# A change to a kernel

A Trainium2 kernel in raw Bass. Each change is traced through the code before it is run; then its result is given, and at the end why.

## The inputs

From the reference program:

~~~python
D_MODEL = 1024
BATCH = 1
SEQ = 512
DEPTH = 2
MEM_LEN = 256
N_MIXERS = 2
N_A = (DEPTH + N_MIXERS - 1) // N_MIXERS
N_B = DEPTH // N_MIXERS
ROPE_THETA = 10000.0
NORM_EPS = 1e-6
DA_HEADS = D_MODEL // 128
DA_QK_DIM = 64
DA_V_DIM = 2 * DA_QK_DIM
DA_Q_BLOCK = 128
DB_PAIRS = ((128, 1), (512, 4), (2048, 16))
DB_SLOTS = 8
DB_HEAD_DIM = 128
DB_Q_BLOCK = 64
XA_HEADS = 4
XA_HEAD_DIM = D_MODEL // XA_HEADS
D_FF = 4 * D_MODEL
kernel_name = 'hybrid_diff_dilated_encoder'
_drawn_inputs = setup_inputs
def setup_inputs(seed: int = 0) -> dict:
    key = jax.random.key(seed)
    ks = jax.random.split(key, 24)
    def gain(k, shape):
        return 1.0 + 0.05 * jax.random.normal(k, shape, jnp.float32)
    def weight(k, shape, fan_in):
        return jax.random.normal(k, shape, jnp.float32) * (fan_in ** -0.5)
    D = D_MODEL
    da_w = DA_HEADS * DA_V_DIM
    db_w = len(DB_PAIRS) * DB_SLOTS * DB_HEAD_DIM
    xa_w = XA_HEADS * XA_HEAD_DIM
    x = jax.random.normal(ks[0], (BATCH, SEQ, D), jnp.float32)
    mem = jax.random.normal(ks[1], (BATCH, MEM_LEN, D), jnp.float32)
    positions = (jnp.arange(SEQ, dtype=jnp.int32)[None, :]
                 + jax.random.randint(ks[2], (BATCH, 1), 0, 1024, dtype=jnp.int32))
    return {
        'x': x,
        'mem': mem,
        'positions': positions,
        'mix_pre_g': gain(ks[3], (DEPTH, D)),
        'mix_post_g': gain(ks[4], (DEPTH, D)),
        'da_w_qkv': weight(ks[5], (N_A, D, 3 * da_w), D),
        'da_lambda': 0.1 * jax.random.normal(ks[6], (N_A, 4, DA_QK_DIM), jnp.float32),
        'da_subln_g': gain(ks[7], (N_A, DA_V_DIM)),
        'da_w_o': weight(ks[8], (N_A, da_w, D), da_w),
        'db_w_qkv': weight(ks[9], (N_B, D, 3 * db_w), D),
        'db_w_o': weight(ks[10], (N_B, DB_SLOTS * DB_HEAD_DIM, D), DB_SLOTS * DB_HEAD_DIM),
        'xa_pre_g': gain(ks[11], (DEPTH, D)),
        'mem_g': gain(ks[12], (DEPTH, D)),
        'xa_wq': weight(ks[13], (DEPTH, D, xa_w), D),
        'xa_wkv': weight(ks[14], (DEPTH, D, 2 * xa_w), D),
        'xa_wo': weight(ks[15], (DEPTH, xa_w, D), xa_w),
        'xa_post_g': gain(ks[16], (DEPTH, D)),
        'ffn_pre_g': gain(ks[17], (DEPTH, D)),
        'w_up': weight(ks[18], (DEPTH, D, D_FF), D),
        'w_down': weight(ks[19], (DEPTH, D_FF, D), D_FF),
        'ffn_post_g': gain(ks[20], (DEPTH, D)),
    }
def setup_inputs(seed=0):
    import zlib
    import numpy as np
    out = dict(_drawn_inputs(seed))
    spreads = {}
    factors = {}
    for name, (base, spread) in spreads.items():
        noise = np.random.default_rng([zlib.crc32(name.encode()), seed]).standard_normal(out[name].shape)
        drawn = base * np.exp(spread * noise) if base else spread * noise
        out[name] = __import__('jax').numpy.asarray(drawn.astype(out[name].dtype))
    for name, factor in factors.items():
        out[name] = (out[name] * factor).astype(out[name].dtype)
    return out
~~~

## The kernel

This version passes the check below. Parts that the changes do not touch are left out, as marked.

~~~python
import math
from contextlib import ExitStack
import numpy as np
import concourse.bass as bass
from concourse import mybir
D = 1024
S = 512
MEM = 256
P = 128
KT = D // P
NB = 512
EPS = 1e-6
THETA = 10000.0
DA_HEADS, DA_DQ = 8, 64
LAMBDA_INIT = 0.8 - 0.6 * math.exp(-0.3 * 0)
GROUPS, DB_DH = 3, 128
HALF = 4
DIL = 4
RADIUS = 64
XA_HEADS, XA_DH = 4, 256
XB = XA_DH // P
# ... lines 22 to 35 left out
    parts, rest = [], 2 * math.pi
# ... lines 37 to 48 left out
UNITS, TOTAL_UNITS = numbered(
    ["qkv0", "o0", "kv0", "xq0", "xo0", "ff0", "qkv1a", "qkv1b", "o1", "kv1", "xq1", "xo1", "ff1"],
    [6, 2, 4, 2, 2, 4 * CHUNKS, 3 * GROUPS, 3 * GROUPS, 2, 4, 2, 2, 4 * CHUNKS])
SPLIT_NAMES = ["pre0", "o0", "mem0", "xpre0", "xo0", "fpre0", "ff0", "pre1", "o1", "mem1", "xpre1", "xo1",
               "fpre1", "ff1"]
SPLITS, _ = numbered(SPLIT_NAMES, [KT * CHUNKS if n.startswith("ff") else KT for n in SPLIT_NAMES])
STAGED_NAMES = [n for n in SPLIT_NAMES if n not in ("o0", "xo0", "o1", "xo1")]
STAGED, _ = numbered(STAGED_NAMES, [KT * CHUNKS if n.startswith("ff") else KT for n in STAGED_NAMES])
STAT_NAMES = ["pre0", "mem0", "mix0", "xpre0", "xa0", "fpre0", "ff0",
              "pre1", "mem1", "mix1", "xpre1", "xa1", "fpre1", "ff1"]
STATS, _ = numbered(STAT_NAMES, [1] * len(STAT_NAMES))
STAT_BEFORE = {"pre0": UNITS["qkv0"] + 1, "ff0": UNITS["qkv1a"], "pre1": UNITS["qkv1a"] + 1, "ff1": TOTAL_UNITS}
# ... lines 61 to 71 left out
POOLED = {n: 4 if n[:2] in ("mi", "xa", "ff") else KT for n in STAT_NAMES}
def summed(name, k=None):
    before = sum(POOLED[n] - 1 for n in STAT_NAMES[:STATS[name]])
# ... lines 75 to 77 left out
def banks_out(u, m, ii=0, nb=4):
    return ii * 4 + (4 * (u // 2) + (m + 1) * (4 // nb))
def residue(ap, r):
    return ap.rearrange("p (l r) -> p r l", r=DIL)[:, r]
def build(nc, x, mem, positions, gains, consts, lam, subln_g, da_w_qkv, da_w_o, db_w_qkv, db_w_o,
# ... lines 83 to 86 left out
    AX = mybir.AxisListType
    def tiles(w):
        return w.rearrange("(r a p) (n c) -> r n p a c", a=2, p=P, c=NB)
    with ExitStack() as ctx:
        def sb(name, shape, dt=f32, scope=ctx):
            return scope.enter_context(nc.sbuf_tensor(name, shape, dt))
        def sem(name):
            return ctx.enter_context(nc.semaphore(name))
        x_sb = sb("x_sb", [P, KT, S])
        y_sb = sb("y_sb", [P, KT, S])
        act_hi = sb("act_hi", [P, KT, S], f32r)
        act_lo = sb("act_lo", [P, KT, S], f32r)
# ... lines 99 to 105 left out
        stage = sb("stage", [P, 2, S])
        half = sb("half", [P, 2, S])
# ... lines 108 to 113 left out
        ones = sb("ones", [P, P])
        ident = sb("ident", [P, P])
        phase4 = sb("phase4", [P, DIL])
        eps = sb("eps", [P, 1])
        rstd_cols = sb("rstd_cols", [P, 2 * DIL])
        small = sb("small", [P, 2, 8])
# ... lines 120 to 132 left out
            v0 = sb("v0", [P, S // P, D], scope=scope)
# ... lines 134 to 136 left out
            v1 = sb("v1", [P, GROUPS, S // P, HALF * P], scope=scope)
        with ExitStack() as scope:
            xq = sb("xq", [P, KT, S], scope=scope)
            xk = sb("xk", [P, KT, MEM], scope=scope)
            xv = sb("xv", [P, MEM // P, D], scope=scope)
# ... lines 142 to 144 left out
            mem_sq = sb("mem_sq", [P, KT, MEM], scope=scope)
# ... lines 146 to 149 left out
        ps = ctx.enter_context(nc.psum_tensor("ps", [P, 8, NB], f32))
# ... lines 151 to 155 left out
        bank_out = [sem("bank_out0"), sem("bank_out1")]
        hi_ready = sem("hi_ready")
        lo_ready = sem("lo_ready")
# ... lines 159 to 168 left out
        rope_done = sem("rope_done")
        sub_sq = sem("sub_sq")
        sub_stat = sem("sub_stat")
        sub_ln = sem("sub_ln")
# ... lines 173 to 187 left out
        lam_sums = sem("lam_sums")
# ... lines 189 to 199 stand in the diff
                self.scores = sem(name + "_scores")
                self.taken = sem(name + "_taken")
# ... lines 202 to 223 stand in the diff
            return gain[:, n, k:k + 1]
        def wait_added(engine, post, k):
            by_dve, count = additions(post, k)
            engine.wait_ge(x_ready_dve if by_dve else x_ready, count)
# ... lines 228 to 373 left out
        def _(act):
            def heads_of(g, ii=0):
                act.wait_ge(raw_loaded[g % 4], ii * 32 + 16 * (g // 4 + 1))
                if g >= 2:
                    v, j = divmod(g - 2, 4)
                    if j < 3:
                        act.wait_ge(pair_used, ii * 6 + (3 * v + j + 1))
                    else:
# ... lines 382 to 388 stand in the diff
                    if between:
                        between(j)
                for m in range(5):
                    if m == 0 and u + 1 < TOTAL_UNITS:
                        heads_of(4 * u + 4, ii)
                    if m == 0 and tables_of is not None:
# ... lines 395 to 405 stand in the diff
                    if squares_at is not None:
# ... lines 407 to 413 stand in the diff
                nc.scalar.activation(rstd[:, 0:width], ps[:, stat_bank(name), 0:width], ACT.Ln,
                                     bias=eps[:, 0:1], scale=1.0 / D).then_inc(ln_done, 1)
                act.wait_ge(ln_done, n + 1)
                nc.scalar.activation(rstd[:, 0:width], rstd[:, 0:width], ACT.Exp,
                                     scale=-0.5).then_inc(rstd_ready, 1)
# ... lines 419 to 438 left out
            def sines(layer):
# ... lines 440 to 442 left out
                nc.scalar.activation(sin_sb[:, 0, :], source[:, 2, :], ACT.Sin, scale=cst[:, s:s + 1]).then_inc(tables, 1)
# ... lines 444 to 451 stand in the diff
                            act.wait_ge(a.turned, t - a.lag)
                        exp(a, t)
                    if a.lag <= t < a.n + a.lag:
                        n = t - a.lag
                        act.wait_ge(a.turned, n + 1)
                        if n >= 2:
                            act.wait_ge(a.weighed, n - 1)
                        nc.scalar.activation(a.p[:, n % 2, 0:a.blocks * P], a.turned_all(n),
                                             ACT.Copy).then_inc(a.pT, 1)
                    for after, event in events:
                        h, off = divmod(t - after, a.steps)
                        if off == 0 and 1 <= h <= a.heads:
                            event(a, h - 1)
            def exp_diff(a, t):
                for c in range(2):
                    nc.scalar.activation(a.e[:, t % (a.lag + 1), c * S:(c + 1) * S], ps[:, a.score_bank(t) + c, :], ACT.Exp,
# ... lines 468 to 474 stand in the diff
                w = a.blocks * P
                nc.scalar.activation(a.e[:, t % 3, 0:w], a.e[:, t % 3, 0:w], ACT.Exp,
                                     bias=small[:, t % 2, 2:3], scale=-1.0,
                                     accum_out=small[:, t % 2, 4:5]).then_inc(a.exps, 1)
            def by_token(ap):
                return ap.rearrange("p (l r) -> p r l", r=DIL)
            def by_column(ap):
# ... lines 482 to 492 stand in the diff
                    if h == 0:
                        act.wait_ge(att_l[0].o_out, k + 1)
                        nc.scalar.activation(act_hi[:, k, :], y_sb[:, k, :], ACT.Copy).then_inc(hi_ready, 1)
                return event
            def diff_out(a, h):
# ... lines 498 to 510 stand in the diff
                                     scale=-0.5).then_inc(sub_rstd, 1)
            def diff_head(a, h):
                act.wait_ge(sub_y, h + 1)
                nc.scalar.activation(act_hi[:, h, :], y_sb[:, h, :], ACT.Copy).then_inc(hi_ready, 1)
# ... lines 515 to 521 stand in the diff
                renew("pre0", k, lambda k: act.wait_ge(x_loaded[k // 2], 16))
# ... lines 523 to 527 left out
            nc.scalar.activation(lam_w[:, 2:4], lam_w[:, 0:2], ACT.Exp).then_inc(lam_exp, 1)
            for n in range(1, 4):
                unit(u + n)
# ... lines 531 to 538 stand in the diff
                        u = UNITS["qkv1a" if h == 0 else "qkv1b"]
                        unit(u, lambda m: root("pre1") if m == 0 and h == 0 else None,
                             done=3 if h == 0 else 2)
# ... lines 542 to 545 left out
                        u += 2 * GROUPS
                        if h == 0:
# ... lines 548 to 559 stand in the diff
                        act.wait_ge(mem_loaded, 16 * (layer + 1))
                        for k in range(KT):
                            nc.scalar.activation(mem_sq[:, k, :], mem_sb[:, k, :], ACT.Square).then_inc(sq_ready, 1)
# ... lines 563 to 571 left out
                for n in range(4):
                    def between(j, n=n):
                        renew(f"xpre{layer}", PLAN[4 * n + j][1], post_norm(3 * layer))
                    if n < 2:
                        copies(u + n, lambda m, n=n: xv[:, m, n * NB:(n + 1) * NB], nb=2, between=between)
                    else:
# ... lines 578 to 585 stand in the diff
                root(f"xa{layer}")
                boundary(f"fpre{layer}", 3 * layer + 1, UNITS[f"ff{layer}"])
# ... lines 588 to 620 left out
        def _(dve):
            steps = 0
            def step(ins):
# ... lines 624 to 626 left out
                dve.wait_ge(dve_step, steps)
            def rests_of(g, ii=0):
# ... lines 629 to 635 stand in the diff
                    if between:
                        between(j)
# ... lines 638 to 643 stand in the diff
                        rests_of(4 * u + 6, ii)
                    if bank and m < 4:
                        bank(m)
                    if between and m in (1, 3):
                        between(2 + m // 2)
# ... lines 649 to 663 left out
            def rest(name, k, dst_lo, hi, source):
                dve.wait_ge(hi_ready, SPLITS[name] + k + 1)
                nc.vector.tensor_tensor(dst_lo, source, hi.bitcast(f32), ALU.subtract).then_inc(lo_ready, 1)
# ... lines 667 to 750 left out
            def reduced_angles(layer):
# ... lines 752 to 754 left out
                nc.vector.tensor_scalar(r, angle, 3.1415925, -3.1415925, ALU.min, ALU.max).then_inc(angles, 1)
# ... lines 756 to 769 stand in the diff
                    if 1 <= t <= a.n:
                        probs(a, t - 1, mid)
                    for after, event in events:
# ... lines 773 to 784 stand in the diff
                w, b = a.blocks * P, a.score_bank(t)
                nc.vector.tensor_tensor_reduce(
                    out=a.e[:, t % 3, 0:w], in0=ps[:, b:b + 2, :].rearrange("p b c -> p (b c)")[:, 0:w],
                    in1=mask[:, t % DIL, :], scale=-DB_DH ** -0.5, scalar=3.0e38, op0=ALU.add, op1=ALU.min,
                    accum_out=small[:, t % 2, 2:3]).then_inc(a.taken, 1)
# ... lines 790 to 838 left out
            for n in range(4):
                dst = q0 if n < 2 else k0
                rope_banks(u + n, lambda m, dst=dst, n=n: dst[:, 4 * (n % 2) + m:4 * (n % 2) + m + 1, :],
# ... lines 842 to 864 stand in the diff
                        rest("o1", k, act_lo[:, k, :], act_hi[:, k, :], y_sb[:, k, :])
                return event
            for layer in range(2):
                if layer == 1:
                    for h in range(2):
# ... lines 870 to 878 left out
                        with dve.Fori(0, GROUPS - 1) as g:
# ... lines 880 to 892 stand in the diff
                    if j == 0:
                        dve.wait_ge(rstd_ready, STATS[f"mem{layer}"] + 1)
# ... lines 895 to 901 left out
                def planned(at):
                    i, k = PLAN[at]
                    renew(3 * layer, layer, "mix_post_g", i, f"xpre{layer}", layer, "xa_pre_g", k)
                for n in range(4):
# ... lines 906 to 911 stand in the diff
                            dve.wait_ge(rstd_ready, STATS[f"xpre{layer}"] + 1)
                        dve.wait_ge(bank_done, 4 * (u + n) + m + 1)
# ... lines 914 to 924 stand in the diff
                boundary(3 * layer + 1, layer, "xa_post_g", f"fpre{layer}", layer, "ffn_pre_g",
                         UNITS[f"ff{layer}"])
# ... lines 927 to 973 left out
                        post_normed(5, 1, "ffn_post_g", i)
# ... lines 975 to 987 stand in the diff
                        if early and k == 0:
                            pe.wait_ge(hi_ready, split + 1)
# ... lines 990 to 1019 left out
            def statistic(name, part=None, squares=sq):
                v, width = STAT_BEFORE[name], squares.shape[-1]
                bank = ps[:, stat_bank(name), 0:width]
                if part != 1:
                    if v >= 2:
                        pe.wait_ge(bank_out[v % 2], 4 * (v // 2))
                    pe.wait_ge(sq_summed, summed(name))
                    last = nc.tensor.matmul(bank, ones[:, :], squares[:, 0, :], start=True, stop=(part is None))
                if part == 1:
                    for k in range(4, KT):
                        pe.wait_ge(sq_ready, KT * STATS[name] + k + 1)
                        last = nc.tensor.matmul(bank, ones[:, :], squares[:, k, :], start=False, stop=(k == KT - 1))
                if part != 0:
                    last.then_inc(stat_done, 1)
            def sums_read(name):
                return lambda: pe.wait_ge(ln_done, STATS[name] + 1)
            def columns(v, n):
                pe.wait_ge(bank_out[v % 2], 4 * (v // 2))
                for j in range(2 * DIL):
                    tile = rstd[0:1, :]
                    tile = natural(tile, j) if j < DIL else residue(tile, j - DIL)
                    last = nc.tensor.matmul(ps[:, 4 * (v % 2) + 3, j:j + 1], tile, ones[0:1, 0:1],
# ... lines 1042 to 1055 stand in the diff
                            pe.wait_ge(a.pT, copied)
                        for b in range(a.blocks):
                            last = nc.tensor.transpose(a.turn_banks(n, b),
                                                       a.e[:, n % (a.lag + 1), b * P:(b + 1) * P], ident[:, :])
                        last.then_inc(a.turned, 1)
                    if a.lag < t <= a.n + a.lag:
                        n = t - a.lag - 1
                        pe.wait_ge(a.pT, n + 1)
                        if n % a.steps == 0:
                            o_free(n // a.steps)
                        weigh(n // a.steps, n % a.steps, n).then_inc(a.weighed, 1)
                    h, off = divmod(t - 4, a.steps)
                    if head_stat and off == 0 and 1 <= h <= a.heads:
                        head_stat(h - 1)
            def o_read(read):
                def o_free(h):
                    if h >= 2:
                        pe.wait_ge(read, h - 1)
                return o_free
            def p_of(a, n, b):
                return a.p[:, n % 2, b * P:(b + 1) * P]
            pe.wait_ge(constants, 4)
            u = UNITS["qkv0"]
            for n in range(4):
                if n == 1:
                    statistic("pre0")
                unit(u + n, act_hi, act_lo, SPLITS["pre0"], last_bank=sums_read("pre0") if n == 1 else None,
# ... lines 1083 to 1093 stand in the diff
                    last = nc.tensor.matmul(ps[:, 2 * (t % 2) + c, :], q0[r, h, s * P:(s + 1) * P], k0[r, h, :],
                                            start=True, stop=True)
# ... lines 1096 to 1133 stand in the diff
                                last = nc.tensor.matmul(ps[:, b + 1, (g - 1) * P:g * P], residue(q1[:, g, h, :], r),
                                                        residue(k1[:, g, h, :], r), start=True, stop=True)
                            return last
# ... lines 1137 to 1159 stand in the diff
                split = SPLITS[f"mem{layer}"]
                for n in range(2):
                    unit(u + n, mem_hi, mem_lo, split, tokens=natural, nb=2)
                for n in range(2, 4):
# ... lines 1164 to 1195 stand in the diff
                down = (ff_hi, ff_lo, SPLITS[f"ff{layer}"])
# ... lines 1197 to 1238 left out
~~~

## The check

Each version is built for the chip and then run in the instruction-level simulator with its race detector on. The run must end, and the outputs must be finite and agree with the reference within bounds. A version can fail by a data race, a semaphore race, a deadlock, NaN or inf, wrong values, a read of memory that it has not written, or a refusal by the build. The simulator fills memory that was never written with NaN and refuses most reads of bytes that still belong to an earlier tile.

## Change 1, to the kernel above

~~~diff
--- before.py
+++ after.py
@@ -189,11 +189,12 @@
         lam_exp = sem("lam_exp")
         out_done = sem("out_done")
         class Attention:
-            def __init__(self, name, heads, blocks, wide=False, narrow=False):
+            def __init__(self, name, heads, blocks, wide=False, narrow=False, first_bank=0):
                 self.heads, self.steps, self.blocks = heads, S // P, blocks
+                self.first_bank, self.turned_bank = first_bank, 4 - first_bank
+                self.narrow = narrow
                 self.wide = wide
                 self.single = wide
-                self.depth = 4 if narrow else 2
                 self.lag = 3 if narrow else 2
                 self.n = heads * self.steps
                 self.e, self.p = (el_sb, plT_sb) if wide else (ex_sb, pxT_sb) if narrow else (e_sb, pT_sb)
@@ -202,22 +203,30 @@
                 self.exps = sem(name + "_exps")
                 self.probs = sem(name + "_probs")
                 self.mid = sem(name + "_mid")
+                self.mids = 0
                 self.turned = sem(name + "_turned")
                 self.pT = sem(name + "_pT")
                 self.weighed = sem(name + "_weighed")
                 self.o_out = sem(name + "_o_out")
             def turn_banks(self, n, b):
                 if self.wide:
-                    return ps[:, 4 + b // 4, (b % 4) * P:(b % 4 + 1) * P]
-                return ps[:, 4 if self.single else 4 + n % 2, b * P:(b + 1) * P]
+                    return ps[:, self.turned_bank + b // 4, (b % 4) * P:(b % 4 + 1) * P]
+                return ps[:, self.turned_bank + n % 2, b * P:(b + 1) * P]
             def turned_all(self, n):
                 if self.wide:
-                    return ps[:, 4:6, :].rearrange("p b c -> p (b c)")[:, 0:self.blocks * P]
-                return ps[:, 4 if self.single else 4 + n % 2, 0:self.blocks * P]
+                    both = ps[:, self.turned_bank:self.turned_bank + 2, :]
+                    return both.rearrange("p b c -> p (b c)")[:, 0:self.blocks * P]
+                return ps[:, self.turned_bank + n % 2, 0:self.blocks * P]
             def score_bank(self, t):
-                return t % 4 if self.depth == 4 else 2 * (t % 2)
+                return self.first_bank + 2 * (t % 2)
+            def out_bank(self, h):
+                return self.turned_bank + 2 + h % 2
+            def narrow_scores(self, t):
+                return ps[:, t % 2, 0:MEM]
+            def cross_bank(self, k):
+                return (6 if k // XB % 2 else 2) + k % XB
         att_d = Attention("diff", DA_HEADS, S // P)
-        att_l = [Attention(f"dil{h}", HALF, S // P + 2, wide=True) for h in range(2)]
+        att_l = [Attention(f"dil{h}", HALF, S // P + 2, wide=True, first_bank=4 * (1 - h)) for h in range(2)]
         att_x = [Attention(f"cross{i}", XA_HEADS, MEM // P, narrow=True) for i in range(2)]
         def gcol(layer, name, k):
             n = layer * len(LAYER_GAINS) + LAYER_GAINS.index(name)
@@ -382,7 +391,7 @@
                         act.wait_ge(bank_done, ii * 8 + 4 * (v + 1))
                 nc.scalar.activation(w_hi[:, g % 2], raw[:, g % 4], ACT.Copy).then_inc(w_hi_ready, 1)
             def unit(u, bank=None, ii=0, nb=4, between=None, done=2,
-                     second=2, tables_of=None):
+                     second=2, tables_of=None, first_steps=None):
                 for j in range(2):
                     if 2 + j >= done:
                         heads_of(4 * u + 2 + j, ii)
@@ -395,11 +404,13 @@
                         sines(tables_of)
                     if m == second and u + 1 < TOTAL_UNITS:
                         heads_of(4 * u + 5, ii)
+                    if first_steps and m < first_steps[2]:
+                        attention(first_steps[0], first_steps[1], m)
                     if bank and m < nb:
                         bank(m)
                     if between and m in (1, 3):
                         between(2 + m // 2)
-            def copies(u, dst, nb=4, width=NB, scale=None, squares_at=None, between=None, second=2):
+            def copies(u, dst, nb=4, width=NB, scale=None, squares_at=None, between=None, second=2, first_steps=None):
                 def bank(m):
                     src = ps[:, 4 * (u % 2) + m, 0:width]
                     act.wait_ge(bank_done, 4 * u + (m + 1) * (4 // nb))
@@ -407,7 +418,7 @@
                         nc.scalar.activation(sq[:, squares_at + m, 0:width], src, ACT.Square).then_inc(sq_ready, 1)
                     nc.scalar.activation(dst(m), src, ACT.Copy, scale=scale(m) if scale else 1.0
                                          ).then_inc(bank_out[u % 2], 4 // nb)
-                unit(u, bank, nb=nb, between=between, second=second)
+                unit(u, bank, nb=nb, between=between, second=second, first_steps=first_steps)
             def root(name, width=S):
                 n = STATS[name]
                 act.wait_ge(stat_done, n + 1)
@@ -444,8 +455,8 @@
                 act.wait_ge(angles, 2 * layer + 2)
                 nc.scalar.activation(cos_sb[:, 0, :], source[:, 3, :], ACT.Sin).then_inc(tables, 1)
                 nc.scalar.preload_act_table_set("natural_log_exp_and_others")
-            def attention(a, exp, *events):
-                for t in range(a.n + max(e[0] for e in events) + 1):
+            def attention(a, exp, started, *events):
+                for t in range(started, a.n + max(e[0] for e in events) + 1 if events else started + 1):
                     if t < a.n:
                         act.wait_ge(a.taken, t + 1)
                         if t > a.lag:
@@ -468,7 +479,7 @@
                                          bias=small[:, t % 2, 2 + c:3 + c],
                                          accum_out=small[:, t % 2, 4 + c:5 + c]).then_inc(a.exps, 1)
             def exp_cross(a, t):
-                nc.scalar.activation(a.e[:, t % (a.lag + 1), 0:MEM], ps[:, a.score_bank(t), 0:MEM], ACT.Exp,
+                nc.scalar.activation(a.e[:, t % (a.lag + 1), 0:MEM], a.narrow_scores(t), ACT.Exp,
                                      bias=small[:, t % 2, 2:3],
                                      accum_out=small[:, t % 2, 4:5]).then_inc(a.exps, 1)
             def exp_dilated(a, t):
@@ -482,11 +493,11 @@
                 return ap.rearrange("p (r l) -> p r l", r=DIL)
             def dilated_to_y(a, h):
                 act.wait_ge(a.weighed, a.steps * (h + 1))
-                nc.scalar.activation(by_token(y_sb[:, h, :]), by_column(ps[:, 6 + h % 2, :]),
+                nc.scalar.activation(by_token(y_sb[:, h, :]), by_column(ps[:, a.out_bank(h), :]),
                                      ACT.Copy).then_inc(a.o_out, 1)
             def dilated_split(a, h):
                 act.wait_ge(a.weighed, a.steps * (h + 1))
-                nc.scalar.activation(by_token(act_hi[:, HALF + h, :]), by_column(ps[:, 6 + h % 2, :]),
+                nc.scalar.activation(by_token(act_hi[:, HALF + h, :]), by_column(ps[:, a.out_bank(h), :]),
                                      ACT.Copy).then_inc(hi_ready, 1)
             def first_half_split(k):
                 def event(a, h):
@@ -498,13 +509,13 @@
                 act.wait_ge(a.weighed, a.steps * (h + 1))
                 if h >= 2:
                     act.wait_ge(sub_stat, h - 1)
-                nc.scalar.activation(stage[:, h % 2, :], ps[:, 6 + h % 2, :], ACT.Square).then_inc(sub_sq, 1)
-                nc.scalar.activation(y_sb[:, h, :], ps[:, 6 + h % 2, :], ACT.Copy).then_inc(a.o_out, 1)
+                nc.scalar.activation(stage[:, h % 2, :], ps[:, att_d.out_bank(h), :], ACT.Square).then_inc(sub_sq, 1)
+                nc.scalar.activation(y_sb[:, h, :], ps[:, att_d.out_bank(h), :], ACT.Copy).then_inc(a.o_out, 1)
             def diff_root(a, h):
                 act.wait_ge(sub_stat, h + 1)
                 if h >= 2:
                     act.wait_ge(sub_y, h - 1)
-                nc.scalar.activation(half[:, h % 2, :], ps[:, 6 + h % 2, :], ACT.Ln, bias=eps[:, 0:1],
+                nc.scalar.activation(half[:, h % 2, :], ps[:, att_d.out_bank(h), :], ACT.Ln, bias=eps[:, 0:1],
                                      scale=1.0 / P).then_inc(sub_ln, 1)
                 act.wait_ge(sub_ln, h + 1)
                 nc.scalar.activation(half[:, h % 2, :], half[:, h % 2, :], ACT.Exp,
@@ -515,7 +526,7 @@
             def head_split(a, h):
                 act.wait_ge(a.weighed, a.steps * (h + 1))
                 for b in range(XB):
-                    nc.scalar.activation(act_hi[:, XB * h + b, :], ps[:, 6 + b, :], ACT.Copy).then_inc(hi_ready, 1)
+                    nc.scalar.activation(act_hi[:, XB * h + b, :], ps[:, a.cross_bank(XB * h + b), :], ACT.Copy).then_inc(hi_ready, 1)
             nc.scalar.preload_act_table_set("natural_log_exp_and_others")
             heads_of(0)
             for k in range(KT):
@@ -531,8 +542,8 @@
             copy_columns(u + 4, 1)
             for n in range(2):
                 copies(u + 4 + n, lambda m, n=n: v0[:, m, n * NB:(n + 1) * NB],
-                       scale=lambda m: rstd_cols[:, m:m + 1])
-            attention(att_d, exp_diff, (2, diff_out), (5, diff_root), (7, diff_head))
+                       scale=lambda m: rstd_cols[:, m:m + 1], first_steps=(att_d, exp_diff, 2) if n == 1 else None)
+            attention(att_d, exp_diff, 2, (2, diff_out), (5, diff_root), (7, diff_head))
             for layer in range(2):
                 if layer == 1:
                     for h in range(2):
@@ -548,12 +559,13 @@
                             copy_columns(u, 2)
                         for g in range(GROUPS):
                             copies(u + g, lambda m, g=g: v1[:, g, m, :],
-                                   scale=lambda m, g=g: rstd_cols[:, m + (DIL if g else 0):][:, 0:1])
+                                   scale=lambda m, g=g: rstd_cols[:, m + (DIL if g else 0):][:, 0:1],
+                                   first_steps=(att_l[h], exp_dilated, 2) if g == GROUPS - 1 else None)
                         if h == 0:
-                            attention(att_l[h], exp_dilated, (2, dilated_to_y))
+                            attention(att_l[h], exp_dilated, 2, (2, dilated_to_y))
                         else:
-                            attention(att_l[h], exp_dilated, (2, dilated_split),
-                                      *[(k - 3, first_half_split(k)) for k in range(HALF)])
+                            attention(att_l[h], exp_dilated, 2, (2, dilated_split),
+                                      *[(k - 2, first_half_split(k)) for k in range(HALF)])
                 u = UNITS[f"o{layer}"]
                 def mem_squares(j):
                     if j == 0:
@@ -578,8 +590,8 @@
                         copies(u + n, lambda m, n=n: xk[:, 4 * (n - 2) + m, :], width=MEM, between=between)
                 u = UNITS[f"xq{layer}"]
                 unit(u, lambda m: root(f"xpre{layer}") if m == 0 else None)
-                unit(u + 1)
-                attention(att_x[layer], exp_cross, (3, head_split))
+                unit(u + 1, first_steps=(att_x[layer], exp_cross, 2))
+                attention(att_x[layer], exp_cross, 2, (3, head_split))
                 u = UNITS[f"xo{layer}"]
                 for n in range(2):
                     copies(u + n, lambda m, n=n: y_sb[:, 4 * n + m, :], squares_at=4 * n, second=4 if n == 1 else 2)
@@ -629,7 +641,7 @@
                 dve.wait_ge(w_hi_ready, ii * 8 + (g + 1))
                 nc.vector.tensor_tensor(w_lo[:, g % 2], raw[:, g % 4], w_hi[:, g % 2].bitcast(f32),
                                         ALU.subtract).then_inc(w_lo_ready, 1)
-            def unit(u, bank=None, ii=0, between=None, done=2, ahead=2, second=2):
+            def unit(u, bank=None, ii=0, between=None, done=2, ahead=2, second=2, first_steps=None):
                 for j in range(2):
                     if 2 + j >= done:
                         rests_of(4 * u + 2 + j, ii)
@@ -638,6 +650,8 @@
                 for m in range(5):
                     if m == 0 and u + 1 < TOTAL_UNITS:
                         rests_of(4 * u + 4, ii)
+                    if m == 0 and first_steps:
+                        first_steps()
                     if m == second and u + 1 < TOTAL_UNITS:
                         rests_of(4 * u + 5, ii)
                     if m == 3 and ahead == 3:
@@ -756,14 +770,12 @@
                 dve.wait_ge(angles, 2 * layer + 1)
                 step(nc.vector.scalar_tensor_tensor(turns, r, -1.0, r, ALU.mult, ALU.max))
                 nc.vector.tensor_scalar(cosine, turns, -1.0, math.pi / 2, ALU.mult, ALU.add).then_inc(angles, 1)
-            def attention(a, take, probs, *events):
-                mids = 0
+            def attention(a, take, probs, steps, *events):
                 def mid(ins):
-                    nonlocal mids
-                    mids += 1
+                    a.mids += 1
                     ins.then_inc(a.mid, 1)
-                    dve.wait_ge(a.mid, mids)
-                for t in range(a.n + max([1] + [e[0] for e in events]) + 1):
+                    dve.wait_ge(a.mid, a.mids)
+                for t in steps:
                     if t < a.n:
                         dve.wait_ge(a.scores, t + 1)
                         take(a, t, mid)
@@ -773,12 +785,13 @@
                         h, off = divmod(t - after, a.steps)
                         if off == 0 and 1 <= h <= a.heads:
                             event(h - 1)
-            def take_max(width, count):
-                def take(a, t, mid):
-                    b = a.score_bank(t)
-                    nc.vector.tensor_reduce(small[:, t % 2, 2:2 + count], ps[:, b:b + count, 0:width], AX.X, ALU.max,
-                                            negate=True).then_inc(a.taken, 1)
-                return take
+            def take_max(a, t, mid):
+                if a.narrow:
+                    scores, count = a.narrow_scores(t), 1
+                else:
+                    scores, count = ps[:, a.score_bank(t):a.score_bank(t) + 2, :], 2
+                nc.vector.tensor_reduce(small[:, t % 2, 2:2 + count], scores, AX.X, ALU.max,
+                                        negate=True).then_inc(a.taken, 1)
             def take_masked(a, t, mid):
                 if t >= 3:
                     dve.wait_ge(a.turned, t - 2)
@@ -842,23 +855,23 @@
                            4 * n, DA_DQ // 2, scaling=scalings_at.get(n), done=3 if n else 2, ahead=3,
                            second=2 if n else 0, between=angles_between(0) if n == 0 else None)
             unit(u + 4, done=3)
-            unit(u + 5)
             dve.wait_ge(lam_exp, 1)
             step(nc.vector.tensor_tensor(lam_w[:, 4:5], lam_w[:, 3:4], lam_w[:, 2:3], ALU.subtract))
             step(nc.vector.tensor_scalar(lam_w[:, 5:6], lam_w[:, 4:5], -LAMBDA_INIT, None, ALU.add))
+            unit(u + 5, first_steps=lambda: attention(att_d, take_max, probs_diff, range(2)))
             def diff_scale(h):
                 dve.wait_ge(sub_rstd, h + 1)
                 nc.vector.scalar_tensor_tensor(y_sb[:, h, :], y_sb[:, h, :], subg[:, 1:2], half[:, h % 2, :],
                                                ALU.mult, ALU.mult).then_inc(sub_y, 1)
             def diff_rest(h):
                 rest("o0", h, act_lo[:, h, :], act_hi[:, h, :], y_sb[:, h, :])
-            attention(att_d, take_max(S, 2), probs_diff, (6, diff_scale), (8, diff_rest))
+            attention(att_d, take_max, probs_diff, range(2, att_d.n + 9), (6, diff_scale), (8, diff_rest))
             def by_token(ap):
                 return ap.rearrange("p (l r) -> p r l", r=DIL)
             def dilated_rest(h):
                 k = HALF + h
                 rest("o1", k, by_token(act_lo[:, k, :]), by_token(act_hi[:, k, :]),
-                     ps[:, 6 + h % 2, :].rearrange("p (r l) -> p r l", r=DIL))
+                     ps[:, att_l[1].out_bank(h), :].rearrange("p (r l) -> p r l", r=DIL))
             def first_half_rest(k):
                 def event(h):
                     if h == 0:
@@ -880,13 +893,16 @@
                             rope(1, bass.ds(g, 1), g)
                             rope(2, bass.ds(g + 1, 1), g)
                         rope(2 * GROUPS - 1, slice(GROUPS - 1, GROUPS), 0)
-                        for g in range(GROUPS):
-                            unit(u + 2 * GROUPS + g)
+                        a = att_l[h]
                         if h == 0:
                             dve.wait_ge(mask_step, MASK_STEPS)
-                            attention(att_l[h], take_masked, probs_plain)
+                        for g in range(GROUPS):
+                            unit(u + 2 * GROUPS + g, first_steps=None if g < GROUPS - 1 else
+                                 lambda: attention(a, take_masked, probs_plain, range(2)))
+                        if h == 0:
+                            attention(a, take_masked, probs_plain, range(2, a.n + 1))
                         else:
-                            attention(att_l[h], take_masked, probs_plain, (2, dilated_rest),
+                            attention(a, take_masked, probs_plain, range(2, a.n + 3), (2, dilated_rest),
                                       *[(k - 2, first_half_rest(k)) for k in range(HALF)])
                 u = UNITS[f"o{layer}"]
                 def mem_rests(j):
@@ -906,6 +922,7 @@
                     unit(u + n, between=lambda j, n=n: planned(4 * n + j))
                 planned(16)
                 u = UNITS[f"xq{layer}"]
+                a = att_x[layer]
                 for n in range(2):
                     def queries(m, n=n):
                         if n == 0 and m == 0:
@@ -914,11 +931,12 @@
                         nc.vector.scalar_tensor_tensor(xq[:, 4 * n + m, :], ps[:, 4 * ((u + n) % 2) + m, :],
                                                        XA_DH ** -0.5, rstd[:, :], ALU.mult, ALU.mult
                                                        ).then_inc(bank_out[(u + n) % 2], 1)
-                    unit(u + n, queries)
+                    unit(u + n, queries, first_steps=None if n == 0 else
+                         lambda: attention(a, take_max, probs_plain, range(2)))
                 def head_rests(h):
                     for k in range(XB * h, XB * (h + 1)):
-                        rest(f"xo{layer}", k, act_lo[:, k, :], act_hi[:, k, :], ps[:, 6 + k % XB, :])
-                attention(att_x[layer], take_max(MEM, 1), probs_plain, (3, head_rests))
+                        rest(f"xo{layer}", k, act_lo[:, k, :], act_hi[:, k, :], ps[:, a.cross_bank(k), :])
+                attention(a, take_max, probs_plain, range(2, a.n + 4), (3, head_rests))
                 for n in range(2):
                     unit(UNITS[f"xo{layer}"] + n)
                 dve.wait_ge(rstd_ready, STATS[f"xa{layer}"] + 1)
@@ -975,13 +993,15 @@
         @block.tensor
         def _(pe):
             def unit(u, hi, lo, split, ii=0, split_ii=0, tokens=None, nb=4, width=NB, last_bank=None, before=None,
-                     early=False):
+                     early=False, after_first=None):
                 s = 4 * (u % 2)
                 if u >= 2:
                     pe.wait_ge(bank_out[u % 2], ii * 4 + 4 * (u // 2))
                 for j in range(4):
                     if j == 3 and before:
                         before()
+                    if j == 1 and after_first:
+                        after_first()
                     pe.wait_ge(w_lo_ready, ii * 8 + (4 * u + j + 1))
                     for a in range(2):
                         k = 2 * j + a
@@ -1042,14 +1062,16 @@
                                             start=True, stop=True)
                 last.then_inc(cols_done, 1)
                 return lambda: pe.wait_ge(cols_read, n)
-            def attention(a, scores, scores_read, per_step, weigh, o_free, head_stat=None):
-                for t in range(a.n + a.lag + 3):
+            def attention(steps, a, scores, scores_read, per_step, weigh, o_free, banks_free, head_stat=None):
+                for t in steps:
                     if t < a.n:
-                        if t >= a.depth:
-                            pe.wait_ge(scores_read, per_step * (t - a.depth + 1))
+                        if t >= 2:
+                            pe.wait_ge(scores_read, per_step * (t - 1))
                         scores(t // a.steps, t % a.steps, t).then_inc(a.scores, 1)
                     if a.lag <= t < a.n + a.lag:
                         n = t - a.lag
+                        if n == 0:
+                            banks_free()
                         pe.wait_ge(a.probs, n + 1)
                         copied = n if a.single else n - 1
                         if copied > 0:
@@ -1083,11 +1105,7 @@
                      early=(n == 0))
             pe.wait_ge(rstd_ready, STATS["pre0"] + 1)
             read = columns(u + 4, 1)
-            for n in range(2):
-                unit(u + 4 + n, act_hi, act_lo, SPLITS["pre0"], tokens=natural, last_bank=read if n == 0 else None)
-            pe.wait_ge(rope_done, 16)
-            for n in range(2):
-                pe.wait_ge(bank_out[(u + 4 + n) % 2], banks_out(u + 4 + n, 3))
+            unit(u + 4, act_hi, act_lo, SPLITS["pre0"], tokens=natural, last_bank=read)
             def scores_diff(h, s, t):
                 for c in range(2):
                     r = slice(c * DA_DQ, (c + 1) * DA_DQ)
@@ -1096,38 +1114,51 @@
                 return last
             def weigh_diff(h, s, n):
                 for b in range(S // P):
-                    last = nc.tensor.matmul(ps[:, 6 + h % 2, s * P:(s + 1) * P], v0[:, b, h * P:(h + 1) * P],
+                    last = nc.tensor.matmul(ps[:, att_d.out_bank(h), s * P:(s + 1) * P], v0[:, b, h * P:(h + 1) * P],
                                             p_of(att_d, n, b), start=(b == 0), stop=(b == S // P - 1))
                 return last
             def head_stat(h):
                 pe.wait_ge(sub_sq, h + 1)
                 pe.wait_ge(att_d.o_out, h + 1)
-                nc.tensor.matmul(ps[:, 6 + h % 2, :], ones[:, :], stage[:, h % 2, :], start=True,
+                nc.tensor.matmul(ps[:, att_d.out_bank(h), :], ones[:, :], stage[:, h % 2, :], start=True,
                                  stop=True).then_inc(sub_stat, 1)
-            attention(att_d, scores_diff, att_d.exps, 2, weigh_diff, o_read(sub_ln), head_stat)
-            pe.wait_ge(att_d.o_out, DA_HEADS)
+            def values_out():
+                last_v = UNITS["qkv0"] + 5
+                pe.wait_ge(bank_out[last_v % 2], banks_out(last_v, 3))
+            diff = (att_d, scores_diff, att_d.exps, 2, weigh_diff, o_read(sub_ln), values_out, head_stat)
+            def diff_starts():
+                pe.wait_ge(rope_done, 16)
+                pe.wait_ge(bank_out[(u + 4) % 2], banks_out(u + 4, 3))
+                attention(range(2), *diff)
+            unit(u + 5, act_hi, act_lo, SPLITS["pre0"], tokens=natural, before=diff_starts)
+            attention(range(2, att_d.n + 1), *diff)
+            pe.wait_ge(att_d.exps, 2 * att_d.n)
+            def mixer_ends():
+                attention(range(att_d.n + 1, att_d.n + 5), *diff)
             for layer in range(2):
                 if layer == 1:
                     split = SPLITS["pre1"]
                     for h in range(2):
                         u = UNITS["qkv1a" if h == 0 else "qkv1b"]
-                        unit(u, act_hi, act_lo, split, last_bank=sums_read("ff0") if h == 0 else None, early=(h == 0))
                         if h == 0:
+                            unit(u, act_hi, act_lo, split, last_bank=sums_read("ff0"), early=True)
                             statistic("pre1")
+                        else:
+                            unit(u, act_hi, act_lo, split, after_first=mixer_ends)
+                            pe.wait_ge(att_l[0].o_out, HALF)
                         with pe.Fori(0, GROUPS - 1) as g:
                             unit(u + 1, act_hi, act_lo, split, g, last_bank=sums_read("pre1"))
                             unit(u + 2, act_hi, act_lo, split, g)
                         unit(u + 2 * GROUPS - 1, act_hi, act_lo, split)
                         read = columns(u + 2 * GROUPS, 2) if h == 0 else None
-                        for g in range(GROUPS):
-                            unit(u + 2 * GROUPS + g, act_hi, act_lo, split, tokens=natural if g == 0 else residue,
+                        u += 2 * GROUPS
+                        for g in range(GROUPS - 1):
+                            unit(u + g, act_hi, act_lo, split, tokens=natural if g == 0 else residue,
                                  last_bank=read if g == 0 else None)
-                        pe.wait_ge(rope_done, 16 + 8 * GROUPS * (h + 1))
-                        for g in range(GROUPS):
-                            v = u + 2 * GROUPS + g
-                            pe.wait_ge(bank_out[v % 2], banks_out(v, 3))
+                        last_v = u + GROUPS - 1
+                        a = att_l[h]
                         def scores_dilated(h, r, t):
-                            b = 2 * (t % 2)
+                            b = a.score_bank(t)
                             nc.tensor.matmul(ps[:, b, :], residue(q1[:, 0, h, :], r), k1[:, 0, h, :],
                                              start=True, stop=True)
                             for g in (1, 2):
@@ -1137,23 +1168,28 @@
                         def weigh_dilated(h, r, n):
                             for b in range(S // P + 2):
                                 g, tile = (0, b) if b < S // P else (b - S // P + 1, r)
-                                last = nc.tensor.matmul(ps[:, 6 + h % 2, r * P:(r + 1) * P],
-                                                        v1[:, g, tile, h * P:(h + 1) * P], p_of(att_l[0], n, b),
+                                last = nc.tensor.matmul(ps[:, a.out_bank(h), r * P:(r + 1) * P],
+                                                        v1[:, g, tile, h * P:(h + 1) * P], p_of(a, n, b),
                                                         start=(b == 0), stop=(b == S // P + 1))
                             return last
-                        if h == 0:
-                            attention(att_l[h], scores_dilated, att_l[h].taken, 1, weigh_dilated, o_read(att_l[h].o_out))
-                            pe.wait_ge(att_l[h].o_out, HALF)
-                        else:
-                            def o_split(head):
-                                if head >= 2:
-                                    pe.wait_ge(lo_ready, SPLITS["o1"] + HALF + head - 1)
-                            attention(att_l[h], scores_dilated, att_l[h].taken, 1, weigh_dilated, o_split)
+                        def o_split(head):
+                            if head >= 2:
+                                pe.wait_ge(lo_ready, SPLITS["o1"] + HALF + head - 1)
+                        def values_out():
+                            pe.wait_ge(bank_out[last_v % 2], banks_out(last_v, 3))
+                        dilated = (a, scores_dilated, a.taken, 1, weigh_dilated,
+                                   o_read(a.o_out) if h == 0 else o_split, values_out)
+                        def dilated_starts():
+                            pe.wait_ge(rope_done, 16 + 8 * GROUPS * (h + 1))
+                            pe.wait_ge(bank_out[(last_v - 1) % 2], banks_out(last_v - 1, 3))
+                            attention(range(2), *dilated)
+                        unit(last_v, act_hi, act_lo, split, tokens=residue, before=dilated_starts)
+                        attention(range(2, a.n + 1), *dilated)
+                        pe.wait_ge(a.taken, a.n)
+                        mixer_ends = lambda dilated=dilated: attention(range(a.n + 1, a.n + 5), *dilated)
                 o = UNITS[f"o{layer}"]
                 split = SPLITS[f"o{layer}"]
-                if layer == 0:
-                    pe.wait_ge(sub_ln, DA_HEADS)
-                unit(o, act_hi, act_lo, split, before=lambda: statistic(f"mem{layer}", squares=mem_sq))
+                unit(o, act_hi, act_lo, split, after_first=mixer_ends, before=lambda: statistic(f"mem{layer}", squares=mem_sq))
                 unit(o + 1, act_hi, act_lo, split, last_bank=sums_read(f"mem{layer}"), before=lambda: statistic(f"mix{layer}", 0))
                 statistic(f"mix{layer}", 1)
                 u = UNITS[f"kv{layer}"]
@@ -1164,32 +1200,41 @@
                     unit(u + n, mem_hi, mem_lo, split, width=MEM, last_bank=sums_read(f"mix{layer}"))
                 u = UNITS[f"xq{layer}"]
                 unit(u, act_hi, act_lo, SPLITS[f"xpre{layer}"], before=lambda: statistic(f"xpre{layer}"))
-                unit(u + 1, act_hi, act_lo, SPLITS[f"xpre{layer}"], last_bank=sums_read(f"xpre{layer}"))
-                for n in range(4):
-                    v = UNITS[f"kv{layer}"] + n
-                    pe.wait_ge(bank_out[v % 2], banks_out(v, 3))
                 def scores_cross(h, s, t):
                     v, m = divmod(XB * h + XB - 1, 4)
                     pe.wait_ge(bank_out[(u + v) % 2], banks_out(u + v, m))
                     for b in range(XB):
-                        last = nc.tensor.matmul(ps[:, a.score_bank(t), 0:MEM], xq[:, XB * h + b, s * P:(s + 1) * P],
+                        last = nc.tensor.matmul(a.narrow_scores(t), xq[:, XB * h + b, s * P:(s + 1) * P],
                                                 xk[:, XB * h + b, :], start=(b == 0), stop=(b == XB - 1))
                     return last
                 def weigh_cross(h, s, n):
                     for d in range(XB):
                         for b in range(MEM // P):
                             c = (XB * h + d) * P
-                            last = nc.tensor.matmul(ps[:, 6 + d, s * P:(s + 1) * P], xv[:, b, c:c + P], p_of(a, n, b),
+                            last = nc.tensor.matmul(ps[:, a.cross_bank(XB * h + d), s * P:(s + 1) * P], xv[:, b, c:c + P], p_of(a, n, b),
                                                     start=(b == 0), stop=(b == MEM // P - 1))
                     return last
                 def split_read(h):
-                    if h >= 1:
-                        pe.wait_ge(lo_ready, SPLITS[f"xo{layer}"] + XB * h)
+                    if h >= 2:
+                        pe.wait_ge(lo_ready, SPLITS[f"xo{layer}"] + XB * (h - 1))
+                def queries_out():
+                    pe.wait_ge(bank_out[(u + 1) % 2], banks_out(u + 1, 3))
                 a = att_x[layer]
-                attention(a, scores_cross, a.exps, 1, weigh_cross, split_read)
-                u = UNITS[f"xo{layer}"]
-                unit(u, act_hi, act_lo, SPLITS[f"xo{layer}"])
-                unit(u + 1, act_hi, act_lo, SPLITS[f"xo{layer}"], before=lambda: statistic(f"xa{layer}", 0))
+                cross = (a, scores_cross, a.exps, 1, weigh_cross, split_read, queries_out)
+                def cross_starts():
+                    for n in range(4):
+                        v = UNITS[f"kv{layer}"] + n
+                        pe.wait_ge(bank_out[v % 2], banks_out(v, 3))
+                    attention(range(2), *cross)
+                unit(u + 1, act_hi, act_lo, SPLITS[f"xpre{layer}"], last_bank=sums_read(f"xpre{layer}"),
+                     before=cross_starts)
+                attention(range(2, a.n + 1), *cross)
+                xo = UNITS[f"xo{layer}"]
+                pe.wait_ge(a.exps, a.n)
+                pe.wait_ge(lo_ready, SPLITS[f"xo{layer}"] + XB * (XA_HEADS - 1))
+                unit(xo, act_hi, act_lo, SPLITS[f"xo{layer}"],
+                     after_first=lambda: attention(range(a.n + 1, a.n + 6), *cross))
+                unit(xo + 1, act_hi, act_lo, SPLITS[f"xo{layer}"], before=lambda: statistic(f"xa{layer}", 0))
                 statistic(f"xa{layer}", 1)
                 u = UNITS[f"ff{layer}"]
                 up = (act_hi, act_lo, SPLITS[f"fpre{layer}"])
~~~

### Trace

1. Hunks in order.
 - Attention class: adds `first_bank`, `turned_bank = 4 - first_bank`, `out_bank`, `narrow_scores` (banks 0, 1), `cross_bank`, `mids`. The depth of 4 goes. `att_l[0]` gets first_bank 4, `att_l[1]` gets 0.
 - ACT: `unit` and `copies` take `first_steps`. `attention` takes `started`. PSUM reads use the new banks, and `first_half_split` moves from `k - 3` to `k - 2`.
 - DVE: `first_steps` runs at m == 0. `attention` takes a range, `take_max` is one function, and the lambda steps move ahead of unit 5.
 - PE: `after_first` at j == 1; attention is cut into range(2), a middle and an end; `banks_free` added. Waits on `sub_ln`, on `o_out` and for the last value unit are removed or moved.

2. Bank parity. qkv0 is units 0-5, o0 6, kv0 8, xq0 12, xo0 14, ff0 16. With C = CHUNKS, qkv1a starts at 16+4C, qkv1b at 25+4C, o1 at 34+4C, xq1 at 40+4C.
 - Diff: the last value unit 5 is odd and holds banks 4-7; scores use 0-3. Disjoint.
 - `att_l[0]`: last_v = 24+4C is even, banks 0-3; scores use 4-7, turned 0, 1, out 2, 3.
 - `att_l[1]`: last_v = 33+4C is odd, banks 4-7; scores use 0-3.
 - Cross: unit 13 holds 4-7; scores use 0, 1.

3. Are the score banks free when the first two steps are issued?
 - Diff waits `banks_out(4, 3)` = 8+4 = 12, all of unit 4.
 - Dilated waits for last_v-1, the other parity.
 - Cross t=0 waits `banks_out(12, 1)` = 26, the reads of banks 0 and 1. Both steps belong to head 0.
 - Turned and out banks are touched first at n == 0, after `banks_free()`. For cross it waits `banks_out(13, 3)`; DVE reads unit 12 before unit 13, so banks 2 and 3 are free as well.

4. Does the early start deadlock? Take unit 5.
 - PE finishes j = 0..2, then issues scores 0 and 1 in `before()`, needing nothing from the later part of the unit.
 - ACT at m=0 runs `heads_of(24)`: g-2 = 22, v=5, j=2, so `pair_used` 18, met by pair j=2.
 - DVE does `rests_of(24)`, then take(0), take(1), probs(0).
 - ACT does exp(0) at m=0 before `bank(0)`, so probs(0) can proceed. `bank(0)` waits for PE, which needs only w_lo 24, from `rests_of(23)` earlier. ACT m=1 waits taken 2, which DVE has given.
 - Cross has the same order, and xq unit 12 is read before it. No cycle.
 - The ACT range parses as `(a.n + max + 1) if events else started + 1`, so the no-event call runs one trip and `max` is not evaluated.

5. Coverage of the split loops.
 - Diff, n=32, lag 2: 0-1, 2-32, 33-36; the old range ended at 36. t=33 transposes n=31, t=34 weighs it, t=36 gives head_stat(7).
 - Cross, n=16, lag 3: 0-1, 2-16, 17-21, old end 21; n=15 weighs at t=19.
 - DVE ends: diff t=40 for diff_rest(7), cross t=19 for head 3, dilated t=18. `a.mids` continues across the calls, so the mid waits keep counting.

6. The end part inside the next unit.
 - o0 is unit 6, banks 0-3. j=0 is preceded by `att_d.exps` >= 64, so all scores have been read. Ends use 4-7.
 - w_lo 25 and 26 come from unit 5's m=0 and m=2, so j=0 does not wait on an ACT stuck in attention. It contracts heads 0 and 1, split long before.
 - qkv1b is odd, banks 4-7: `a.taken` >= 16 frees them, since dilated exp reads SBUF. Ends use 0-3, and `att_l[0].o_out` >= 4 stands before the loop's unit u+1 overwrites banks 0-3.
 - o1 is even and frees 0-3 by `a.taken`; ends use 4-7.
 - xo0 is unit 14, banks 0-3: heads 0 and 2 sit in 2, 3. `lo_ready` + 6 covers head 2's rest, which follows ACT's read. Head 3 sits in 6, 7, outside the unit.
 - Is `lo_ready` + 6 reachable before the ends? Head 2's last weigh is n=11 at t=15, in the middle range; ACT and DVE process it at t=15. Yes.

7. The removed `sub_ln` wait: can `statistic("mem0")` in unit o0's j == 3 overwrite bank 6 or 7 before diff_root(7) reads it? The stat bank function is left out, so assume a shared bank. The statistic waits `sq_summed`, which follows the mem squares. ACT issues those after its attention, where `act.wait_ge(sub_ln, h + 1)` has already been met for h=7. That orders the read by semaphore. In layer 1 the old code had no such wait either, and out banks 6, 7 and the statistic's waits are unchanged there.

8. Unit o+1 and xo+1 write 4-7. Turned reads are covered by `pT` before each weigh. Head outputs are covered because the last pair of unit o needs the last heads' splits; the per-k waits are in left-out lines.

9. Cross slots. Scores at t wait exps t-1, so bank t%2 has been read by exp(t-2). For `small`, take(t) on DVE follows probs(t-2), which follows exp(t-2). Output banks alternate by head; `split_read` at h=2 waits +2, head 0's two rests; at h=3 +4. Correct for two-deep reuse.

10. `k - 2` on ACT: k=0 fires at t = 4-2 = 2, the first trip of `started` 2; k=3 at t=5; dilated_split(0) at t=6. hi_ready therefore counts k=0..3, then 4. DVE fires at the same t. At t=2 DVE waits ACT's event, which waits turned 1, needing probs 1 from t=1: closed. act_hi[:, 0] is overwritten only after ACT's copies waited for last_v's bank_done.

11. Late binding. The h=0 `mixer_ends` is called in qkv1b's first unit, before `a = att_l[h]` rebinds, so `weigh_dilated` still sees `att_l[0]`. At o1 `a` is `att_l[1]`; `a = att_x[layer]` comes later. Cross keeps `u` at xq because the output unit is now named `xo`.

12. Data overwritten during the delayed ends. qkv1b's rope writes q1 and k1 after DVE waited scores 16. v1 is copied by ACT after `dilated_to_y(3)` waited weighed 16. mem squares likewise follow the last weighed wait.

13. Operands. Narrow `take_max` reduces [P, 256] to [P, 1]; the diff form [P, 2, 512] to [P, 2]. VectorE takes one PSUM input each time. Transposes and unit matmuls stay in separate banks, so the PSUM page's zero-region clearing in the Trainium skill cannot disturb the open groups. The lambda steps wait for an exp that ACT issued before unit 1.

14. Weighing. No fault follows from the printed lines. The riskiest access is the statistic over a former output bank after the dropped `sub_ln` wait, closed by `act.wait_ge(sub_ln, h + 1)` ahead of the mem squares. Remaining doubt lies in left-out lines (per-k waits, stat banks, scope overlap). The forecast is a pass.

Verdict before the run: it passes the check (chance of passing: 82 in 100).

### Result

The version passed the check.

## Why change 1 passed

A near version failed with a data race:

~~~text
PsumBankConflict: PSUM bank conflict (core 0): DVE READ(ps) and the earlier PE WRITE(ps) both use PSUM bank 0, partitions 0-31, and nothing orders them: the earlier instruction is PE instruction #1574 and engine DVE is only synchronized with PE instructions through #1570.
Prior Instruction I-8677 :  PE Matmult out=[dt.float32@ps_set+256:[[4096, 128], [1, 256]]] in=[dt.float32@xk_set+256:[[2048, 128], [1, 256]], dt.float32@xq_set+768:[[4096, 128], [1, 128]]] start_tensor_calc=False stop_tensor_calc=True tile_size=(128, 128) tile_position=(0, 0)  update:S[cross0_scores]++1
[cut]
~~~

From that version to this one (the hunks that bear on the fault; 3 others are left out):

~~~diff
--- before.py
+++ after.py
@@ -196,5 +196,4 @@
                 self.wide = wide
                 self.single = wide
-                self.depth = 4 if narrow else 2
                 self.lag = 3 if narrow else 2
                 self.n = heads * self.steps
@@ -224,5 +223,5 @@
                 return self.turned_bank + 2 + h % 2
             def narrow_scores(self, t):
-                return ps[:, t % 2, t // 2 % 2 * MEM:(t // 2 % 2 + 1) * MEM]
+                return ps[:, t % 2, 0:MEM]
             def cross_bank(self, k):
                 return (6 if k // XB % 2 else 2) + k % XB
@@ -1067,6 +1066,6 @@
                 for t in steps:
                     if t < a.n:
-                        if t >= a.depth:
-                            pe.wait_ge(scores_read, per_step * (t - a.depth + 1))
+                        if t >= 2:
+                            pe.wait_ge(scores_read, per_step * (t - 1))
                         scores(t // a.steps, t % a.steps, t).then_inc(a.scores, 1)
                     if a.lag <= t < a.n + a.lag:
@@ -1227,8 +1226,8 @@
                         v = UNITS[f"kv{layer}"] + n
                         pe.wait_ge(bank_out[v % 2], banks_out(v, 3))
-                    attention(range(3), *cross)
+                    attention(range(2), *cross)
                 unit(u + 1, act_hi, act_lo, SPLITS[f"xpre{layer}"], last_bank=sums_read(f"xpre{layer}"),
                      before=cross_starts)
-                attention(range(3, a.n + 1), *cross)
+                attention(range(2, a.n + 1), *cross)
                 xo = UNITS[f"xo{layer}"]
                 pe.wait_ge(a.exps, a.n)
~~~

The most delicate new access is the cross scores issued inside the query unit. `narrow_scores` puts step t in `ps[:, t % 2, 0:MEM]`, so steps 0 and 2 share bank 0. What keeps this right is `if t >= 2: pe.wait_ge(scores_read, per_step * (t - 1))`, with `scores_read` being `a.exps`: step 2 needs exps 1. ACT issues exp(0) only after `a.taken` reaches 1, so both readers of step 0, DVE's `take_max` and ACT's exp, are done.

The near version gave step 2 the other half of bank 0 (columns 256 to 511), kept depth 4, so no wait on exps before t = 4, and ran `range(3)` in `cross_starts`. Its message names a PE write at `ps_set+256` with `xq_set+768` = 512 + 2·128: step 2, second matmul, `cross0_scores`. The DVE read of bank 0 is likely `take_max` for step 0; sync through #1570, four matmuls before #1574, fits that if the numbers count only matmuls.

The PSUM page states the rule and the message applies it: two engines on one bank and 32-partition quadrant collide even at disjoint columns, so the engines need an order between them. Whole-bank reuse with the exps wait gives it.

On a chip. No chip run of this version is shown, and a pass in the simulator leaves that open.

The trace in hindsight. The forecast was right. Step 9 decided it: "Scores at t wait exps t-1, so bank t%2 has been read by exp(t-2)"; it left DVE's read implicit, which exp(t-2) follows through `a.taken`. Step 5's "dilated t=18" is false for `att_l[0]`: DVE's `range(2, a.n + 1)` with n = 16 ends at 16; only `att_l[1]` reaches 18. Step 14 ranked the statistic as riskiest, whereas the near run broke on the cross score banks. Steps 7 and 8 rested on left-out lines: the statistic's bank was assumed, and step 7 closed layer 1 by its likeness to the old code without following DVE's `dilated_rest` read. The pass settles the doubts about per-k waits, stat banks and scopes for the simulator only.

To carry over. When score tiles are packed as two halves of one PSUM bank or issued further ahead, check for each reuse that the writer waits for every other engine's reads of that bank, because disjoint columns do not separate engines.
